# A change to a kernel

A Trainium2 kernel in Tile for eight cores. Each change is traced through the code before it is run; then its result is given, and at the end why.

## The inputs

From the reference program:

~~~python
D_MODEL = 1024
BATCH = 1
SEQ = 1024
DEPTH = 1
N_MEM = 256
D_MIX = D_MODEL
POOL_WIDTH = D_MIX // 2
POOL_WINDOWS = (2, 4, 8, 16)
POOL_GROUPS = len(POOL_WINDOWS)
POOL_GROUP_DIM = POOL_WIDTH // POOL_GROUPS
SGU_WIDTH = D_MIX - POOL_WIDTH
SGU_HEADS = 4
SGU_HEAD_DIM = SGU_WIDTH // SGU_HEADS
CHUNK = 128
D_IN_PROJ = POOL_WIDTH + 2 * SGU_WIDTH
XATTN_HEADS = 4
XATTN_HEAD_DIM = D_MODEL // XATTN_HEADS
D_FF = 2816
CONV_WIDTH = 3
EPS = 1e-6
kernel_name = "hybrid_pool_sgu_memxattn_convffn"
_drawn_inputs = setup_float32
def setup_float32(seed: int = 0) -> dict:
    key = jax.random.key(0)
    ks = jax.random.split(key, 24)
    f32 = jnp.float32
    n = lambda k, shape, s: (jax.random.normal(k, shape, f32) * s)
    gain = lambda k, shape: 1.0 + 0.05 * jax.random.normal(k, shape, f32)
    L = DEPTH
    return {
        "x": jax.random.normal(ks[0], (BATCH, SEQ, D_MODEL), f32),
        "mem": jax.random.normal(ks[1], (BATCH, N_MEM, D_MODEL), f32),
        "norm_mix_g": gain(ks[2], (L, D_MODEL)),
        "w_in": n(ks[3], (L, D_MODEL, D_IN_PROJ), D_MODEL ** -0.5),
        "pool_w": n(ks[4], (L, POOL_GROUPS, POOL_GROUP_DIM, POOL_GROUP_DIM), POOL_GROUP_DIM ** -0.5),
        "pool_scale": 1.0 + 0.1 * jax.random.normal(ks[5], (L, POOL_WIDTH), f32),
        "sgu_g": gain(ks[6], (L, SGU_WIDTH)),
        "sgu_w": n(ks[7], (L, SGU_HEADS, CHUNK, CHUNK), CHUNK ** -0.5),
        "sgu_b": 1.0 + 0.05 * jax.random.normal(ks[8], (L, SGU_HEADS, CHUNK), f32),
        "w_out": n(ks[9], (L, D_MIX, D_MODEL), D_MIX ** -0.5),
        "norm_xattn_g": gain(ks[10], (L, D_MODEL)),
        "mem_norm_g": gain(ks[11], (L, D_MODEL)),
        "wq": n(ks[12], (L, D_MODEL, D_MODEL), D_MODEL ** -0.5),
        "wk": n(ks[13], (L, D_MODEL, D_MODEL), D_MODEL ** -0.5),
        "wv": n(ks[14], (L, D_MODEL, D_MODEL), D_MODEL ** -0.5),
        "wo": n(ks[15], (L, D_MODEL, D_MODEL), D_MODEL ** -0.5),
        "norm_ffn_g": gain(ks[16], (L, D_MODEL)),
        "w_up": n(ks[17], (L, D_MODEL, 2 * D_FF), D_MODEL ** -0.5),
        "conv_w": n(ks[18], (L, CONV_WIDTH, 2 * D_FF), CONV_WIDTH ** -0.5),
        "conv_b": n(ks[19], (L, 2 * D_FF), 0.02),
        "w_down": n(ks[20], (L, D_FF, D_MODEL), D_FF ** -0.5),
        "final_norm_g": gain(ks[21], (D_MODEL,)),
    }
def setup_float32(seed=0):
    import zlib
    import numpy as np
    out = dict(_drawn_inputs(seed))
    spreads = {}
    factors = {'sgu_g': 4.086,
     'sgu_b': 3.144,
     'norm_xattn_g': 8.0,
     'mem_norm_g': 8.0,
     'conv_b': 27.457,
     'norm_ffn_g': 8.0}
    for name, (base, spread) in spreads.items():
        noise = np.random.default_rng([zlib.crc32(name.encode()), seed]).standard_normal(out[name].shape)
        drawn = base * np.exp(spread * noise) if base else spread * noise
        out[name] = __import__('jax').numpy.asarray(drawn.astype(out[name].dtype))
    for name, factor in factors.items():
        out[name] = (out[name] * factor).astype(out[name].dtype)
    return out
def setup_inputs():
    return {k: jnp.asarray(v).astype(jnp.bfloat16) for k, v in setup_float32(0).items()}
~~~

## The kernel

This version passes the check below. Lines that stand in the diff are not repeated here, as marked.

~~~python
import numpy as np
from concourse import bass, mybir
from concourse.libnrt import (
    PhysicalAddress,
    get_dma_mask_from_physical,
    logical_to_physical_core_id,
)
F16 = mybir.dt.float16
BF = mybir.dt.bfloat16
F32 = mybir.dt.float32
ALU = mybir.AluOpType
ACTF = mybir.ActivationFunctionType
AX = mybir.AxisListType
EPS = 1e-6
POOL_WINDOWS = (2, 4, 8, 16)
HALO = 16
NF = 704
def input_shard_spec():
    quarter = ("core_b", "hbm")
    return {
        "wk": (None, None, quarter),
        "wv": (None, None, quarter),
        "w_down": (None, quarter, None),
    }
def band_table():
    out = np.zeros((2, HALO + 128, 4, 128), np.float32)
    t = np.arange(128)
    for first in (0, 1):
        for g, w in enumerate(POOL_WINDOWS):
            count = np.minimum(t + 1, w) if first == 0 else np.full(128, w)
            for s in range(-HALO, 128):
                if first == 0 and s < 0:
                    continue
                inside = (t - s >= 0) & (t - s < w)
# ... lines 35 to 46 stand in the diff
        self.base = arm.logical - self.rank
        self.arm = arm
    def phys(self, r):
        return logical_to_physical_core_id(
            self.base + r, self.arm.node_id_4, trn_type="TRN2"
        )
    def mask(self, r):
        return get_dma_mask_from_physical(self.arm.pa.phys, self.phys(r))
    def dst(self, ap, r, sem):
        pa = PhysicalAddress.from_phys(self.phys(r))
        return bass.Dst(ap, rid=pa.rid, pnc=pa.pnc, write_sem=sem.sem)
    def group(self):
        g = self.rank // 4 * 4
        return [g + i for i in range(4)]
    def split_masks(self, ranks, per):
        taken, out = 0, []
        for r in ranks:
            free = self.mask(r) & ~taken
            mine = [e for e in range(16) if free >> e & 1][:per]
            assert len(mine) == per
            m = sum(1 << e for e in mine)
            taken |= m
            out.append(m)
        return out
def kernel(tc, ins, outs):
    nc = tc.nc
    with (
        tc.tile_pool(name="sb", bufs=1) as sb,
        tc.psum_pool(name="ps", bufs=6) as ps,
        tc.psum_pool(name="psh", bufs=1) as psh,
    ):
        with tc.manual_schedule():
            build(tc, nc, ins, outs[0], sb, ps, psh)
def build(tc, nc, ins, out, sb, ps, psh):
    V, A, P, T, S = nc.vector, nc.scalar, nc.gpsimd, nc.tensor, nc.sync
    def tile(shape, dt, name):
        return sb.tile(shape, dt, name=name, tag=name)
# ... lines 84 to 90 stand in the diff
        return ps.tile([128, 512 if dt == F32 else 1024], dt, name=name, tag="b")
    def mm(o, l, r, start, stop, **k):
        T.matmul(o, l, r, start=start, stop=stop, skip_group_check=True, **k)
    def copy(i, o, in_):
        if i % 2:
            A.activation(out=o, in_=in_, func=ACTF.Copy)
        else:
            V.tensor_copy(out=o, in_=in_)
    def flat(ap):
# ... lines 100 to 108 stand in the diff
    pid = S.partition_id()
    x_sb = tile([128, 1024], BF, "x_sb")
    xh_sb = tile([HALO, 1024], BF, "xh_sb")
    S.dma_start(out=x_sb[:], in_=ins["x"][0, bass.ds(pid * 128, 128), :])
    w_in = tile([128, 8, 1536], BF, "w_in")
    w_in_d = ins["w_in"][0].rearrange("(k p) n -> p k n", p=128)
    def load_w_in(c):
        for h in range(2):
            ks, cs = slice(4 * h, 4 * h + 4), slice(512 * c, 512 * c + 512)
            S.dma_start(out=w_in[:, ks, cs], in_=w_in_d[:, ks, cs])
    load_w_in(2)
    S.dma_start(
        out=xh_sb[:], in_=ins["x"][0, bass.ds((pid + 7) % 8 * 128 + (128 - HALO), HALO), :]
# ... lines 122 to 137 stand in the diff
    P.memset(sgb[:], 0.0)
    P.dma_start(out=sgb[0:1, :], in_=ins["sgu_b"][0:1].rearrange("o h t -> o (h t)"))
    band = tile([128, 512], F16, "band")
    bandh = tile([HALO, 512], F16, "bandh")
    ppid = P.partition_id()
    first = (ppid + 7) // 8
    band_v = band_d[:, :, :, :].rearrange("f s g t -> f s (g t)")
    P.dma_start(out=band[:], in_=band_v[bass.ds(first, 1), HALO:, :].rearrange("f s n -> (f s) n"))
# ... lines 146 to 153 stand in the diff
    wv = tile([128, 8, 256], BF, "wv")
    S.dma_start(out=wk[:], in_=ins["wk"][0].rearrange("(k p) n -> p k n", p=128))
    S.dma_start(out=wv[:], in_=ins["wv"][0].rearrange("(k p) n -> p k n", p=128))
    w_out = tile([128, 8, 1024], BF, "w_out")
    w_out_d = ins["w_out"][0].rearrange("(k p) n -> p k n", p=128)
    for h in (2, 3, 0, 1):
        S.dma_start(out=w_out[:, 2 * h : 2 * h + 2, :], in_=w_out_d[:, 2 * h : 2 * h + 2, :])
    wq = tile([128, 8, 1024], BF, "wq")
    wq_d = ins["wq"][0].rearrange("(k p) n -> p k n", p=128)
    for h in range(4):
        cs = slice(256 * h, 256 * h + 256)
        S.dma_start(out=wq[:, :, cs], in_=wq_d[:, :, cs])
    wo = tile([128, 8, 1024], BF, "wo")
    wo_d = ins["wo"][0].rearrange("(k p) n -> p k n", p=128)
# ... lines 168 to 231 stand in the diff
        V.memset(ones[:], 1.0)
        mean = tile([128, 128], BF, "mean")
        V.memset(mean[:], 1.0 / 1024)
        eps = tile([128, 1], F32, "eps")
        V.memset(eps[:], EPS)
        def bc(col, n):
            k = col.shape[1]
            return col.unsqueeze(2).to_broadcast([128, k, n])
        def inv_sqrt(o, x, scale=1.0):
            A.activation(out=o, in_=x, func=ACTF.Ln, scale=scale, bias=eps[0 : o.shape[0], :])
            A.activation(out=o, in_=o, func=ACTF.Exp, scale=-0.5)
        def rms_rows(x, rows, nm, eng):
            ss = tile([128, 1], F32, nm + "_ss")
            junk = tmp([128, 1024], BF, nm + "_sq", "junk", 2)
            if eng == "act":
                A.activation(out=junk[0:rows, :], in_=x, func=ACTF.Square, accum_out=ss[0:rows, :])
            else:
                V.scalar_tensor_tensor(
                    out=junk[0:rows, :], in0=x, scalar=1.0, in1=x, op0=ALU.mult, op1=ALU.mult,
                    accum_out=ss[0:rows, :],
                )
# ... lines 253 to 276 stand in the diff
        for h in range(2):
            V.tensor_tensor(
                out=xnT[:, 4 * h : 4 * h + 4, :],
                in0=tp[:, 512 * h : 512 * h + 512].rearrange("p (k t) -> p k t", k=4),
                in1=bc(g_mix[:, 4 * h : 4 * h + 4], 128),
                op=ALU.mult,
            )
        xnh = half([HALO, 1024], "xnh")
        rsh = rms_rows(xh_sb[:], HALO, "xh", "dve")
        A.preload_act_table(ACTF.Gelu)
        V.tensor_scalar(
            out=xnh[:], in0=xh_sb[:], scalar1=rsh[0:HALO, :], scalar2=None, op0=ALU.mult
        )
        xnhT = tile([128, 8, HALO], F16, "xnhT")
        def halo_transposes():
            tph = bank(F16, "xhtp")
            for k in range(8):
                T.transpose(
                    tph[:, HALO * k : HALO * k + HALO],
                    xnh[:, 128 * k : 128 * k + 128],
                    ident[0:HALO, 0:HALO],
                )
            V.tensor_tensor(
                out=xnhT[:],
                in0=tph[:, 0 : 8 * HALO].rearrange("p (k t) -> p k t", k=8),
                in1=bc(g_mix, HALO),
                op=ALU.mult,
            )
        wT = tile([128, 512], BF, "wT")
        def spatial_weights():
            wtp = bank(name="wtp")
            for h in range(4):
                mm(wtp[:, 128 * h : 128 * h + 128], sgw[:, h, :], ident, h == 0, h == 3)
            V.tensor_tensor(
                out=wT[:].rearrange("p (h t) -> p h t", h=4),
                in0=wtp[:].rearrange("p (h t) -> p h t", h=4),
                in1=mask.unsqueeze(1).to_broadcast([128, 4, 128]),
                op=ALU.mult,
            )
        vps = bank(name="v")
        for k in range(8):
            mm(vps[:], xnT[:, k, :], w_in[:, k, 1024:1536], k == 0, k == 7)
        v = full([128, 512], "v")
# ... lines 320 to 325 stand in the diff
        V.bn_aggr(out=mv[:], in_=st[:])
        ups = bank(name="u")
        for k in range(8):
            for j in range(4):
                mm(
                    ups[:, 128 * j : 128 * j + 128],
                    w_in[:, k, 512 + 128 * j : 640 + 128 * j],
                    xnT[:, k, :],
                    j == 0 and k == 0,
                    k == 7,
                )
# ... lines 337 to 342 stand in the diff
        V.tensor_scalar(
            out=vc[:], in0=v[:], scalar1=mv[:, 0:1], scalar2=rstd[:], op0=ALU.subtract, op1=ALU.mult
        )
        vn = tile([128, 512], F16, "vn")
        V.tensor_tensor(out=vn[:], in0=vc[:], in1=sgg[:], op=ALU.mult)
        pps = bank(name="p")
        for k in range(8):
            mm(pps[:], xnT[:, k, :], w_in[:, k, 0:512], k == 0, k == 7)
        p_sb = tile([128, 512], F16, "p_sb")
        A.activation(out=p_sb[:], in_=pps[:], func=ACTF.Copy)
        phps = bank(name="ph")
        for k in range(8):
            mm(phps[0:HALO, :], xnhT[:, k, :], w_in[:, k, 0:512], k == 0, k == 7)
        ph_sb = tile([HALO, 512], F16, "ph_sb")
        A.activation(out=ph_sb[:], in_=phps[0:HALO, :], func=ACTF.Copy)
        y = tile([128, 8, 128], F16, "y")
        zps = bank(name="z")
        mm(zps[:], ones[:], sgb[:], True, False)
        for h in range(4):
            cs = slice(128 * h, 128 * h + 128)
            mm(zps[:, cs], vn[:, cs], wT[:, cs], False, True)
        V.tensor_tensor(out=flat(y[:, 4:8, :]), in0=u[:], in1=zps[:], op=ALU.mult)
        dps = bank(name="d")
        for g in range(4):
            cs = slice(128 * g, 128 * g + 128)
            mm(dps[:, cs], p_sb[:, cs], band[:, cs], g == 0, False)
        for g in range(4):
            cs = slice(128 * g, 128 * g + 128)
            mm(dps[:, cs], ph_sb[:, cs], bandh[:, cs], False, True)
        d_sb = tile([128, 512], F16, "d_sb")
        V.tensor_copy(out=d_sb[:], in_=dps[:])
# ... lines 374 to 382 stand in the diff
                T.transpose(
                    mtp[:, 128 * k : 128 * k + 128], memn[:, 128 * k : 128 * k + 128], ident
                )
            V.tensor_tensor(
                out=memT[:, :, 128 * m : 128 * m + 128],
                in0=mtp[:].rearrange("p (k t) -> p k t", k=8),
                in1=bc(g_mem, 128),
                op=ALU.mult,
            )
        mem_norm(0)
        yps = bank(name="yp")
        for g in range(4):
            cs = slice(128 * g, 128 * g + 128)
            mm(yps[:, cs], plw[:, g, :], d_sb[:, cs], g == 0, True)
        V.tensor_tensor(
            out=y[:, 0:4, :],
            in0=yps[:].rearrange("p (g t) -> p g t", g=4),
            in1=bc(p_scale, 128),
# ... lines 401 to 407 stand in the diff
                mm(
                    kps[:, 256 * dblk : 256 * dblk + 256],
                    wk[:, k, 128 * dblk : 128 * dblk + 128],
                    memT[:, k, :],
                    dblk == 0 and k == 0,
                    k == 7,
                )
        A.activation(out=kv[:, 0:512], in_=kps[:], func=ACTF.Copy)
        vvps = bank(name="vv")
        for m in range(2):
            for k in range(8):
                mm(
                    vvps[:, 256 * m : 256 * m + 256],
                    memT[:, k, 128 * m : 128 * m + 128],
                    wv[:, k, :],
                    m == 0 and k == 0,
                    k == 7,
# ... lines 425 to 434 stand in the diff
        wup = tmp([128, 8, 1408], BF, "wup", "w_in", 1)
        wup_d = ins["w_up"][0].rearrange("(k p) n -> p k n", p=128)
        for h in range(2):
            ks = slice(4 * h, 4 * h + 4)
            S.dma_start(out=wup[:, ks, 0:704], in_=wup_d[:, ks, bass.ds(c4 * NF, 704)])
            S.dma_start(
                out=wup[:, ks, 704:768], in_=wup_d[:, ks, bass.ds(c4 * NF + 2816 + 640, 64)]
            )
            S.dma_start(out=wup[:, ks, 768:1408], in_=wup_d[:, ks, bass.ds(c4 * NF + 2816, 640)])
        wdn = tmp([128, 6, 1024], BF, "wdn", "w_out", 1)
        P.memset(wdn[64:128, 5, :], 0.0)
        S.dma_start(
            out=wdn[:, 0:5, :], in_=ins["w_down"][0, 0:640, :].rearrange("(k p) n -> p k n", p=128)
        )
        S.dma_start(out=wdn[0:64, 5, :], in_=ins["w_down"][0, 640:704, :])
        def norm_T(nm, g, dst_half):
            sq = tmp([128, 8, 128], BF, nm + "_sq", "junk", 2)
            hg = tmp([128, 8, 128], F32, nm + "_hg", "hg", 1)
            sps = bank(name=nm + "_ss")
            for h in range(2):
                ks = slice(4 * h, 4 * h + 4)
                A.activation(out=sq[:, ks, :], in_=hT[:, ks, :], func=ACTF.Square)
                V.tensor_tensor(
                    out=hg[:, ks, :], in0=hT[:, ks, :], in1=bc(g[:, ks], 128), op=ALU.mult
                )
            for k in range(8):
                mm(sps[:, 0:128], mean[:], sq[:, k, :], k == 0, k == 7)
            r = tile([128, 128], F32, nm + "_r")
            inv_sqrt(r[:], sps[:, 0:128])
            for h in range(2):
                V.tensor_tensor(
                    out=dst_half(h),
                    in0=hg[:, 4 * h : 4 * h + 4, :],
                    in1=r[:].unsqueeze(1).to_broadcast([128, 4, 128]),
                    op=ALU.mult,
                )
        xq = half([128, 8, 128], "xq")
        norm_T("na", g_att, lambda h: xq[:, 4 * h : 4 * h + 4, :])
        qT = tile([128, 8, 128], F16, "qT")
        mx = tile([128, 4], F32, "mx")
        nm = tile([128, 4], F32, "nm")
        sm = tile([128, 4], F32, "sm")
        rsum = tile([128, 4], F32, "rsum")
        e = half([128, 4, 256], "e")
        pr = half([128, 4, 256], "pr")
        prT = tile([128, 8, 128], F16, "prT")
        oT = tile([128, 8, 128], F16, "oT")
        def queries(hd):
            qps = bank(name="q")
            for k in range(8):
                for j in range(2):
                    jj = 2 * hd + j
                    mm(
                        qps[:, 128 * j : 128 * j + 128],
                        wq[:, k, 128 * jj : 128 * jj + 128],
                        xq[:, k, :],
                        j == 0 and k == 0,
                        k == 7,
                    )
            A.activation(
                out=flat(qT[:, 2 * hd : 2 * hd + 2, :]), in_=qps[:, 0:256], func=ACTF.Copy
            )
        def softmax(hd):
            sps = bank(name="s")
            for dblk in range(2):
                mm(
                    sps[:, 0:256],
                    qT[:, 2 * hd + dblk, :],
                    kv_all[:, hd, 256 * dblk : 256 * dblk + 256],
                    dblk == 0,
                    dblk == 1,
                )
            one = slice(hd, hd + 1)
            V.reduce_max(out=mx[:, one], in_=sps[:, 0:256], axis=AX.X)
            V.tensor_scalar(
                out=nm[:, one], in0=mx[:, one], scalar1=-1.0 / 16, scalar2=None, op0=ALU.mult
            )
            A.activation(
# ... lines 513 to 518 stand in the diff
            )
        def transpose_probs(hd):
            ptp = bank(F16, "ptp")
            for m in range(2):
                T.transpose(
                    ptp[:, 128 * m : 128 * m + 128], pr[:, hd, 128 * m : 128 * m + 128], ident
                )
            V.tensor_copy(out=flat(prT[:, 2 * hd : 2 * hd + 2, :]), in_=ptp[:, 0:256])
        def values(hd):
            ops = bank(name="o")
            for dblk in range(2):
                for m in range(2):
                    at = 512 + 256 * m + 128 * dblk
                    mm(
                        ops[:, 128 * dblk : 128 * dblk + 128],
                        kv_all[:, hd, at : at + 128],
                        prT[:, 2 * hd + m, :],
                        dblk == 0 and m == 0,
                        m == 1,
                    )
            V.tensor_copy(out=flat(oT[:, 2 * hd : 2 * hd + 2, :]), in_=ops[:, 0:256])
        for i in range(7):
            if i < 4:
                queries(i)
            if 0 <= i - 1 < 4:
                softmax(i - 1)
            if 0 <= i - 2 < 4:
                transpose_probs(i - 2)
            if 0 <= i - 3 < 4:
                hd = i - 3
# ... lines 549 to 554 stand in the diff
        for h in range(2):
            group_gather(
                flat(xo[h][:]), lambda c: xf[h][:, c, :], (s_x0, s_x1)[h], xf[h][:]
            )
        tail = tile([128, 16], F16, "tail")
        for h in range(2):
            V.tensor_copy(
                out=tail[:, 8 * h : 8 * h + 8].rearrange("p (k t) -> p k t", k=4),
                in_=xo[h][:, :, 126:128],
            )
# ... lines 565 to 582 stand in the diff
        for h in range(2):
            hps = bank(name="h2")
# ... lines 585 to 591 stand in the diff
        V.tensor_copy(out=cv[:], in_=cps[:, 0:44])
        def wcols(b):
            if b < 5:
                return slice(128 * b, 128 * b + 128)
            if b < 10:
                return slice(768 + 128 * (b - 5), 896 + 128 * (b - 5))
            return slice(640, 768)
        def coef(t, b):
            return cv[:, 11 * t + b : 11 * t + b + 1]
        acts = [tile([128, 512], BF, f"act{b}") for b in range(6)]
        V.memset(acts[5][64:128, :], 0.0)
        def up_half(b, bp, h):
            for k in range(4 * h, 4 * h + 4):
                mm(
                    bp[:],
                    wup[:, k, wcols(b)],
                    xf[h][:, :, 128 * (k % 4) : 128 * (k % 4) + 128],
                    k == 0,
                    k == 7,
                )
        fix = tile([128, 11, 2], F32, "fix")
        def halo():
            halo_ps = bank(name="hal")
            for b in range(11):
                for k in range(8):
                    mm(
                        halo_ps[:, 2 * b : 2 * b + 2],
                        wup[:, k, wcols(b)],
                        xfh[:, 2 * k : 2 * k + 2],
                        b == 0 and k == 0,
                        k == 7,
                    )
            hal = tile([128, 11, 2], F32, "hal")
            V.tensor_copy(out=hal[:].rearrange("p b t -> p (b t)"), in_=halo_ps[:, 0:22])
            fix1 = tile([128, 11], F32, "fix1")
# ... lines 627 to 637 stand in the diff
                op0=ALU.mult, op1=ALU.add,
            )
            V.scalar_tensor_tensor(
                out=acc[:, 2:512], in0=bp[:, 0:510], scalar=coef(0, b), in1=acc[:, 2:512],
# ... lines 642 to 741 stand in the diff
~~~

## The check

Each version is built for the chip and then run in the instruction-level simulator with its race detector on. The run must end, and the outputs must be finite and agree with the reference within bounds. A version can fail by a data race, a semaphore race, a deadlock, NaN or inf, wrong values, a read of memory that it has not written, or a refusal by the build. The simulator fills memory that was never written with NaN and refuses most reads of bytes that still belong to an earlier tile. Tile gives a tile its slot at its first write; tiles of one tag take their slots in the order in which the code first writes them, while other ready work may be reordered; a deadlock over slots is found when the kernel is built. The race detector takes semaphore waits and drains, with what follows from them, as order. Queue order serves between TensorE's matmuls and transposes, except in the row-tile case below; on another engine it does not order a compute instruction's write after an earlier compute instruction's read, whatever the distance. It also counts as data races, when nothing orders them, two engines on one PSUM bank and 32-partition quadrant, reads included; two matmuls from different row tiles of one tiling mode into one bank and quadrant; and two Pool instructions in which different Q7 cores both read or both write the same 16 partitions, the cores being counted from each operand's start partition. A wait on an engine's compute instruction covers its earlier compute instructions. Most reads of SBUF or PSUM bytes last written under another tensor's name are refused, padding included.

## Change 1, to the kernel above

~~~diff
--- before.py
+++ after.py
@@ -35,12 +35,13 @@
                 out[first, s + HALO, g, :] = inside / count - (t == s)
     return out.astype(np.float16)
 def const_table():
-    out = np.zeros((128, 128 + 128 + 32), np.float16)
+    out = np.zeros((128, 128 + 128 + 224 + 128 + 128), np.float16)
+    p = np.arange(128)
     out[:, 0:128] = np.eye(128)
     out[:, 128:256] = np.triu(np.ones((128, 128)))
-    for p in range(128):
-        out[p, 256 + p % 32] = 1.0
-    return out
+    out[p, 256 + 96 + p % 32] = 1.0
+    out[:, 480:608] = (p[:, None] % 32 == p[None] % 32) / 1024
+    return out[:, :608]
 class Peers:
     def __init__(self, arm):
         self.rank = arm.logical % 8
@@ -84,7 +85,7 @@
     def tmp(shape, dt, name, tag, bufs):
         return sb.tile(shape, dt, name=name, tag=tag, bufs=bufs)
     def half(shape, name, dt=F16):
-        return tmp(shape, dt, name, "half", 5)
+        return tmp(shape, dt, name, "half", 4)
     def full(shape, name):
         return tmp(shape, F32, name, "full", 6)
     def bank(dt=F32, name="bank"):
@@ -100,9 +101,15 @@
         return ap.rearrange("p k t -> p (k t)")
     const_d = nc.inline_tensor(const_table(), name="const_tab")
     band_d = nc.inline_tensor(band_table(), name="band_tab")
-    cst = tile([128, 288], F16, "cst")
+    cst = tile([128, 608], F16, "cst")
+    gm = tile([8, 128], BF, "gm")
+    A.dma_start(out=gm[:], in_=ins["norm_mix_g"][0, :].rearrange("(k p) -> k p", p=128))
     A.dma_start(out=cst[:], in_=const_d[:, :])
-    ident, mask, sel = cst[:, 0:128], cst[:, 128:256], cst[:, 256:288]
+    ident, mask = cst[:, 0:128], cst[:, 128:256]
+    def sel(q):
+        return cst[:, 352 - 32 * q : 480 - 32 * q]
+    sgw = tile([128, 4, 128], BF, "sgw")
+    A.dma_start(out=sgw[:], in_=ins["sgu_w"][0].rearrange("h t s -> t h s"))
     def ln_exp_tables():
         A.preload_act_table_set("natural_log_exp_and_others")
     ln_exp_tables()
@@ -122,16 +129,14 @@
     )
     load_w_in(1)
     load_w_in(0)
-    vecs = tile([36, 128], BF, "vecs")
-    for i, n in enumerate(("norm_mix_g", "norm_xattn_g", "mem_norm_g", "norm_ffn_g")):
+    vecs = tile([28, 128], BF, "vecs")
+    for i, n in enumerate(("norm_xattn_g", "mem_norm_g", "norm_ffn_g")):
         P.dma_start(
             out=vecs[8 * i : 8 * i + 8, :], in_=ins[n][0, :].rearrange("(k p) -> k p", p=128)
         )
     P.dma_start(
-        out=vecs[32:36, :], in_=ins["pool_scale"][0, :].rearrange("(k p) -> k p", p=128)
+        out=vecs[24:28, :], in_=ins["pool_scale"][0, :].rearrange("(k p) -> k p", p=128)
     )
-    sgw = tile([128, 4, 128], BF, "sgw")
-    P.dma_start(out=sgw[:], in_=ins["sgu_w"][0].rearrange("h t s -> t h s"))
     sgg = tile([128, 512], BF, "sgg")
     P.dma_start(out=sgg[:], in_=ins["sgu_g"][0, :].partition_broadcast(128))
     sgb = tile([128, 512], BF, "sgb")
@@ -146,8 +151,6 @@
     P.dma_start(out=bandh[:], in_=band_v[bass.ds(first, 1), :HALO, :].rearrange("f s n -> (f s) n"))
     plw = tile([128, 4, 128], BF, "plw")
     P.dma_start(out=plw[:], in_=ins["pool_w"][0].rearrange("g c d -> c g d"))
-    gfin = tile([128, 1024], BF, "gfin")
-    P.dma_start(out=gfin[:], in_=ins["final_norm_g"][:].partition_broadcast(128))
     mem_sb = tile([128, 2, 1024], BF, "mem_sb")
     S.dma_start(out=mem_sb[:], in_=ins["mem"][0].rearrange("(m p) d -> p m d", p=128))
     wk = tile([128, 8, 256], BF, "wk")
@@ -168,64 +171,77 @@
     for h in range(4):
         S.dma_start(out=wo[:, 2 * h : 2 * h + 2, :], in_=wo_d[:, 2 * h : 2 * h + 2, :])
     c4 = pid % 4
+    pc4 = ppid % 4
     cvec = tile([44, 128], BF, "cvec")
     cw, cb = ins["conv_w"][0], ins["conv_b"]
     for t in range(4):
         src = cw[t : t + 1, :] if t < 3 else cb[0:1, :]
         for base, off in ((0, 0), (5, 2816)):
-            S.dma_start(
+            P.dma_start(
                 out=cvec[11 * t + base : 11 * t + base + 5, :],
-                in_=src[:, bass.ds(c4 * NF + off, 640)].rearrange("o (b p) -> (o b) p", p=128),
+                in_=src[:, bass.ds(pc4 * NF + off, 640)].rearrange("o (b p) -> (o b) p", p=128),
             )
         for hf, off in ((0, 640), (1, 2816 + 640)):
-            S.dma_start(
+            P.dma_start(
                 out=cvec[11 * t + 10 : 11 * t + 11, 64 * hf : 64 * hf + 64],
-                in_=src[:, bass.ds(c4 * NF + off, 64)],
-            )
+                in_=src[:, bass.ds(pc4 * NF + off, 64)],
+            )
+    gfin = tile([128, 256], BF, "gfin")
+    for q in range(4):
+        P.dma_start(
+            out=gfin[32 * q : 32 * q + 32, :],
+            in_=ins["final_norm_g"][256 * q : 256 * q + 256].partition_broadcast(32),
+        )
     kv_all = tile([128, 4, 1024], F16, "kv_all")
     xf = [tile([128, 4, 512], F16, f"xf{i}") for i in range(2)]
     xfh = tile([128, 16], F16, "xfh")
     P.memset(xfh[:], 0.0)
-    h2r = tile([128, 1024], BF, "h2r")
     rb = [tile([128, 1024], BF, f"rb{j}") for j in range(4)]
-    fin = [tile([128, 2, 1024], BF, f"fin{j}") for j in range(4)]
+    fin = [tile([128, 8, 256], BF, f"fin{j}") for j in range(4)]
     for j in range(4):
         P.memset(fin[j][:], 0.0)
-    shared = [kv_all, *xf, xfh, h2r, *rb, *fin]
+    shared = [kv_all, *xf, xfh, *rb, *fin]
     with tc.collective(
-        replica_groups=[list(range(8))], shared_outs=[t[:] for t in shared], sems=13
+        replica_groups=[list(range(8))], shared_outs=[t[:] for t in shared], sems=14
     ) as cc:
         s_kv, s_x0, s_x1, s_xh, s_h2 = cc.sems[:5]
-        s_rb, s_fin = cc.sems[5:9], cc.sems[9:13]
+        s_rb, s_fin, s_sent = cc.sems[5:9], cc.sems[9:13], cc.sems[13]
+        sent = [0] * 8
         def arms():
             for arm in tc.SwitchCoreId([mybir.EngineType.Pool]):
                 yield Peers(arm)
+        def send(p, transfers):
+            cc.remote_dma_fused(
+                [
+                    bass.RemoteDMATransfer(dma_engine_mask=m, srcs=[src], dsts=[dst])
+                    for m, src, dst in transfers
+                ],
+                local_sem=s_sent,
+            )
+            union = 0
+            for m, _, _ in transfers:
+                union |= m
+            sent[p.rank] += bin(union).count("1")
         def group_gather(src, dst_of, sem, dst):
             for p in arms():
                 ranks = p.group()
-                cc.remote_dma_fused(
+                send(
+                    p,
                     [
-                        bass.RemoteDMATransfer(
-                            dma_engine_mask=m,
-                            srcs=[src],
-                            dsts=[p.dst(dst_of(p.rank % 4), r, sem)],
-                        )
+                        (m, src, p.dst(dst_of(p.rank % 4), r, sem))
                         for r, m in zip(ranks, p.split_masks(ranks, 4))
-                    ]
+                    ],
                 )
             cc.wait_inc(sem, 16, acquire=[dst])
         def group_scatter_rows(src, dst, sem):
             for p in arms():
                 ranks, c = p.group(), p.rank % 4
-                cc.remote_dma_fused(
+                send(
+                    p,
                     [
-                        bass.RemoteDMATransfer(
-                            dma_engine_mask=m,
-                            srcs=[src[32 * i : 32 * i + 32, :]],
-                            dsts=[p.dst(dst[32 * c : 32 * c + 32, :], r, sem)],
-                        )
+                        (m, src[32 * i : 32 * i + 32, :], p.dst(dst[32 * c : 32 * c + 32, :], r, sem))
                         for i, (r, m) in enumerate(zip(ranks, p.split_masks(ranks, 4)))
-                    ]
+                    ],
                 )
             cc.wait_inc(sem, 16, acquire=[dst[:]])
         ones = tile([128, 128], BF, "ones")
@@ -253,24 +269,26 @@
             rs = tile([128, 1], F32, nm + "_rs")
             inv_sqrt(rs[0:rows, :], ss[0:rows, :], 1.0 / 1024)
             return rs
+        quarter_mean = tile([128, 128], F32, "quarter_mean")
+        zero = tile([128, 512], BF, "zero")
+        V.memset(zero[:], 0.0)
+        def warm(ps_tile, n):
+            for _ in range(n):
+                mm(ps_tile[:], zero[:, 0:128], zero[:], True, True)
+        gps = bank(name="gps")
+        warm(gps, 7)
+        mm(gps[:, 0:8], gm[:], ident[0:8, 0:8], True, True)
+        g_mix = tile([128, 8], F32, "g_mix")
+        V.tensor_copy(out=g_mix[:], in_=gps[:, 0:8])
         xn = half([128, 1024], "xn")
         rs = rms_rows(x_sb[:], 128, "x", "act")
         V.tensor_scalar(out=xn[:], in0=x_sb[:], scalar1=rs[:], scalar2=None, op0=ALU.mult)
         hT = psh.tile([128, 8, 128], F32, name="hT", tag="h")
         for j in range(8):
             mm(hT[:, j, :], x_sb[:, 128 * j : 128 * j + 128], ident, j % 4 == 0, False)
-        vps = bank(name="vps")
-        mm(vps[:, 0:36], vecs[:], ident[0:36, 0:36], True, True)
-        gv = tile([128, 36], F32, "gv")
-        V.tensor_copy(out=gv[:], in_=vps[:, 0:36])
-        g_mix, g_att, g_mem, g_ffn, p_scale = (
-            gv[:, 0:8],
-            gv[:, 8:16],
-            gv[:, 16:24],
-            gv[:, 24:32],
-            gv[:, 32:36],
-        )
         xnT = tile([128, 8, 128], F16, "xnT")
+        wps = bank(name="warm")
+        warm(wps, 3)
         tp = bank(F16, "xtp")
         for k in range(8):
             T.transpose(tp[:, 128 * k : 128 * k + 128], xn[:, 128 * k : 128 * k + 128], ident)
@@ -320,6 +338,13 @@
         A.activation(out=v[:], in_=vps[:], func=ACTF.Gelu)
         halo_transposes()
         spatial_weights()
+        vps = bank(name="vps")
+        mm(vps[:, 0:28], vecs[:], ident[0:28, 0:28], True, True)
+        gv = tile([128, 28], F32, "gv")
+        V.tensor_copy(out=gv[:], in_=vps[:, 0:28])
+        g_att, g_mem, g_ffn, p_scale = (
+            gv[:, 0:8], gv[:, 8:16], gv[:, 16:24], gv[:, 24:28],
+        )
         st = tile([128, 6], F32, "st")
         V.bn_stats(out=st[:], in_=v[:])
         mv = tile([128, 2], F32, "mv")
@@ -337,6 +362,7 @@
         u = full([128, 512], "u")
         A.activation(out=u[:], in_=ups[:], func=ACTF.Gelu)
         ln_exp_tables()
+        rsm = [rms_rows(mem_sb[:, m, :], 128, f"mem{m}", ("act", "dve")[m]) for m in range(2)]
         rstd = tile([128, 1], F32, "rstd")
         inv_sqrt(rstd[:], mv[:, 1:2])
         vc = full([128, 512], "vc")
@@ -374,9 +400,8 @@
         memT = tile([128, 8, 256], F16, "memT")
         def mem_norm(m):
             memn = half([128, 1024], "memn")
-            rsm = rms_rows(mem_sb[:, m, :], 128, f"mem{m}", "act")
             V.tensor_scalar(
-                out=memn[:], in0=mem_sb[:, m, :], scalar1=rsm[:], scalar2=None, op0=ALU.mult
+                out=memn[:], in0=mem_sb[:, m, :], scalar1=rsm[m][:], scalar2=None, op0=ALU.mult
             )
             mtp = bank(F16, f"mtp{m}")
             for k in range(8):
@@ -401,7 +426,11 @@
             op=ALU.mult,
         )
         mem_norm(1)
-        kv = half([128, 1024], "kv")
+        def project_into_hT(w, rhs, ks, last):
+            order = [(k, j) for j in range(8) for k in ks] if last else [(k, j) for k in ks for j in range(8)]
+            for k, j in order:
+                mm(hT[:, j, :], w[:, k, 128 * j : 128 * j + 128], rhs[:, k, :], False, last and k == ks[-1])
+        kv = tile([128, 1024], F16, "kv")
         kps = bank(name="k")
         for dblk in range(2):
             for k in range(8):
@@ -425,10 +454,6 @@
                 )
         A.activation(out=kv[:, 512:1024], in_=vvps[:], func=ACTF.Copy)
         group_gather(kv[:], lambda c: kv_all[:, c, :], s_kv, kv_all[:])
-        def project_into_hT(w, rhs, ks, last):
-            order = [(k, j) for j in range(8) for k in ks] if last else [(k, j) for k in ks for j in range(8)]
-            for k, j in order:
-                mm(hT[:, j, :], w[:, k, 128 * j : 128 * j + 128], rhs[:, k, :], False, last and k == ks[-1])
         for ks in ((4, 5), (6, 7), (0, 1)):
             project_into_hT(w_out, y, ks, False)
         project_into_hT(w_out, y, (2, 3), True)
@@ -513,6 +538,8 @@
                 out=e[:, hd, :], in_=sps[:, 0:256], func=ACTF.Exp, bias=nm[:, one],
                 scale=1.0 / 16, accum_out=sm[:, one],
             )
+        def normalise(hd):
+            one = slice(hd, hd + 1)
             V.reciprocal(out=rsum[:, one], in_=sm[:, one])
             V.tensor_scalar(
                 out=pr[:, hd, :], in0=e[:, hd, :], scalar1=rsum[:, one], scalar2=None, op0=ALU.mult
@@ -549,6 +576,8 @@
                 project_into_hT(wo, oT, (2 * hd, 2 * hd + 1), hd == 3)
             if 0 <= i - 2 < 4:
                 values(i - 2)
+            if 0 <= i - 1 < 4:
+                normalise(i - 1)
         xo = [tile([128, 4, 128], F16, f"xo{h}") for h in range(2)]
         norm_T("nf", g_ffn, lambda h: xo[h][:])
         A.preload_act_table(ACTF.Silu)
@@ -565,18 +594,17 @@
         for p in arms():
             if p.rank == 3:
                 ranks = [4, 5, 6, 7]
-                cc.remote_dma_fused(
+                send(
+                    p,
                     [
-                        bass.RemoteDMATransfer(
-                            dma_engine_mask=m, srcs=[tail[:]], dsts=[p.dst(xfh[:], r, s_xh)]
-                        )
+                        (m, tail[:], p.dst(xfh[:], r, s_xh))
                         for r, m in zip(ranks, p.split_masks(ranks, 2))
-                    ]
+                    ],
                 )
             if p.rank >= 4:
                 cc.wait_inc(s_xh, 2, acquire=[xfh[:]])
         h2b = half([128, 8, 128], "h2b")
-        h2t = half([128, 1024], "h2t", BF)
+        h2t = tile([128, 1024], BF, "h2t")
         for h in range(2):
             ks = slice(4 * h, 4 * h + 4)
             copy(h + 1, h2b[:, ks, :], hT[:, ks, :])
@@ -585,7 +613,6 @@
             for j in range(4):
                 mm(hps[:, 128 * j : 128 * j + 128], h2b[:, 4 * h + j, :], ident, j == 0, True)
             copy(h, h2t[:, 512 * h : 512 * h + 512], hps[:])
-        group_scatter_rows(h2t, h2r, s_h2)
         cps = bank(name="cps")
         mm(cps[:, 0:44], cvec[:], ident[0:44, 0:44], True, True)
         cv = tile([128, 44], F32, "cv")
@@ -627,11 +654,12 @@
             V.tensor_tensor(out=fix[:], in0=hal[:], in1=bc(cv[:, 0:11], 2), op=ALU.mult)
             V.tensor_tensor(out=fix1[:], in0=hal[:, :, 1], in1=cv[:, 11:22], op=ALU.mult)
             V.tensor_tensor(out=fix[:, :, 0], in0=fix[:, :, 0], in1=fix1[:], op=ALU.add)
-        def conv(b, bp):
+        def conv(b, bp, between):
             acc = full([128, 512], "acc")
             A.activation(
                 out=acc[:], in_=bp[:], func=ACTF.Identity, bias=coef(3, b), scale=coef(2, b)
             )
+            between()
             V.tensor_tensor(out=acc[:, 0:2], in0=acc[:, 0:2], in1=fix[:, b, :], op=ALU.add)
             V.scalar_tensor_tensor(
                 out=acc[:, 1:512], in0=bp[:, 0:511], scalar=coef(1, b), in1=acc[:, 1:512],
@@ -642,100 +670,101 @@
                 op0=ALU.mult, op1=ALU.add,
             )
             return acc
-        def mixed(bp):
-            m_acc = conv(10, bp)
-            m_val = full([64, 512], "m_val")
-            V.tensor_copy(out=m_val[:], in_=m_acc[64:128, :])
-            m_sil = full([64, 512], "m_sil")
-            A.activation(out=m_sil[:], in_=m_acc[0:64, :], func=ACTF.Silu)
-            V.tensor_tensor(out=acts[5][0:64, :], in0=m_sil[:], in1=m_val[:], op=ALU.mult)
-        def gate(b, bp):
-            ga = conv(b, bp)
-            sil = full([128, 512], "sil")
-            A.activation(out=sil[:], in_=ga[:], func=ACTF.Silu)
-            return sil
-        def value(b, bp, sil):
-            va = conv(5 + b, bp)
-            V.tensor_tensor(out=acts[b][:], in0=sil[:], in1=va[:], op=ALU.mult)
+        gates = {}
+        def product(b, x, y):
+            n = x.shape[0]
+            to = acts[b][0:n, :].rearrange("p (j c i) -> p c j i", j=4, c=4)
+            x, y = (z.rearrange("p (c j i) -> p c j i", j=4, c=4) for z in (x, y))
+            V.tensor_tensor(out=to, in0=x, in1=y, op=ALU.mult)
+        def after(b, acc):
+            def mixed():
+                m_val = full([64, 512], "m_val")
+                V.tensor_copy(out=m_val[:], in_=acc[64:128, :])
+                m_sil = full([64, 512], "m_sil")
+                A.activation(out=m_sil[:], in_=acc[0:64, :], func=ACTF.Silu)
+                product(5, m_sil[:], m_val[:])
+            def gate():
+                gates[b] = full([128, 512], "sil")
+                A.activation(out=gates[b][:], in_=acc[:], func=ACTF.Silu)
+            def value():
+                product(b - 5, gates[b - 5][:], acc[:])
+            return mixed if b == 10 else gate if b < 5 else value
         start = (10, 0, 5, 1)
         bps = {b: bank(name="up") for b in start}
         for b in start:
             up_half(b, bps[b], 0)
         halo()
-        sil = None
         for b in start:
             up_half(b, bps[b], 1)
-        mixed(bps[10])
-        value(0, bps[5], gate(0, bps[0]))
-        sil = gate(1, bps[1])
-        for b in (6, 2, 7, 3, 8, 4, 9):
-            bp = bank(name="up")
-            up_half(b, bp, 0)
-            up_half(b, bp, 1)
-            if b < 5:
-                sil = gate(b, bp)
-            else:
-                value(b - 5, bp, sil)
+        rest = lambda: None
+        for b in start + (6, 2, 7, 3, 8, 4, 9):
+            if b not in start:
+                bps[b] = bank(name="up")
+                up_half(b, bps[b], 0)
+                up_half(b, bps[b], 1)
+            rest = after(b, conv(b, bps[b], rest))
+        rest()
         ln_exp_tables()
         order = [5, 0, 1, 2, 3, 4]
-        def down(j):
-            part = half([128, 1024], "part", BF)
-            for h in range(2):
-                dp = bank(name="dn")
-                for i, b in enumerate(order):
-                    mm(
-                        dp[:],
-                        acts[b][:, 128 * j : 128 * j + 128],
-                        wdn[:, b, 512 * h : 512 * h + 512],
-                        i == 0,
-                        i == 5,
-                    )
-                copy(h, part[:, 512 * h : 512 * h + 512], dp[:])
-            group_scatter_rows(part, rb[j], s_rb[j])
+        V.tensor_copy(out=quarter_mean[:], in_=cst[:, 480:608])
+        stage = tmp([128, 4, 1280], BF, "stage", "wq", 1)
+        def down(j, h):
+            part = stage[:, j, 0:1024]
+            dp = bank(name="dn")
+            for i, b in enumerate(order):
+                mm(
+                    dp[:],
+                    acts[b][:, 128 * j : 128 * j + 128],
+                    wdn[:, b, 512 * h : 512 * h + 512],
+                    i == 0,
+                    i == 5,
+                )
+            copy(h, part[:, 512 * h : 512 * h + 512], dp[:])
+            if h == 1:
+                group_scatter_rows(part, rb[j], s_rb[j])
         def finish(j):
-            fss = sb.tile([32, 2], F32, name="fss", tag="fss", bufs=2)
-            fps = [bank(name="f") for _ in range(2)]
-            junk = sb.tile([32, 512], BF, name="fsq", tag="fsq", bufs=2)
-            for h in range(2):
-                cs = slice(512 * h, 512 * h + 512)
-                mm(fps[h][0:32, :], ident[:, 32 * j : 32 * j + 32], h2r[:, cs], True, False)
-                mm(fps[h][0:32, :], sel, rb[j][:, cs], False, True)
-                A.activation(
-                    out=junk[:], in_=fps[h][0:32, :], func=ACTF.Square, accum_out=fss[:, h : h + 1]
-                )
-            fr = sb.tile([32, 1], F32, name="fr", tag="fr", bufs=2)
-            V.tensor_tensor(out=fr[:], in0=fss[:, 0:1], in1=fss[:, 1:2], op=ALU.add)
-            inv_sqrt(fr[:], fr[:], 1.0 / 1024)
-            fo = sb.tile([32, 1024], BF, name="fo", tag="fo", bufs=2)
-            for h in range(2):
-                cs = slice(512 * h, 512 * h + 512)
-                V.scalar_tensor_tensor(
-                    out=fo[:, cs], in0=fps[h][0:32, :], scalar=fr[:], in1=gfin[0:32, cs],
-                    op0=ALU.mult, op1=ALU.mult,
-                )
+            fps = bank(name="f")
+            for q in range(4):
+                cs = slice(256 * q, 256 * q + 256)
+                mm(fps[:, 0:256], sel(q)[32 * j : 32 * j + 32, :], h2t[32 * j : 32 * j + 32, cs], q == 0, False)
+            for q in range(4):
+                cs = slice(256 * q, 256 * q + 256)
+                mm(fps[:, 0:256], sel(q), rb[j][:, cs], False, q == 3)
+            junk = sb.tile([128, 256], BF, name="fsq", tag="fsq", bufs=2)
+            ssq = sb.tile([128, 1], F32, name="ssq", tag="ssq", bufs=2)
+            A.activation(out=junk[:], in_=fps[:, 0:256], func=ACTF.Square, accum_out=ssq[:])
+            return fps, ssq
+        def finish2(j, fps, ssq):
+            mps = bank(name="m")
+            mm(mps[:, 0:1], quarter_mean[:], ssq[:], True, True)
+            fr = sb.tile([128, 1], F32, name="fr", tag="fr", bufs=2)
+            inv_sqrt(fr[:], mps[:, 0:1])
+            fo = stage[:, j, 1024:1280]
+            V.scalar_tensor_tensor(
+                out=fo, in0=fps[:, 0:256], scalar=fr[:], in1=gfin[:], op0=ALU.mult, op1=ALU.mult
+            )
             for p in arms():
-                c, g = p.rank % 4, p.rank // 4
-                cc.remote_dma_fused(
-                    [
-                        bass.RemoteDMATransfer(
-                            dma_engine_mask=p.mask(0),
-                            srcs=[fo[:]],
-                            dsts=[p.dst(fin[j][32 * c : 32 * c + 32, g, :], 0, s_fin[j])],
-                        )
-                    ]
-                )
+                send(p, [(p.mask(0), fo, p.dst(fin[j][:, p.rank, :], 0, s_fin[j]))])
                 if p.rank == 0:
                     n = sum(
                         bin(get_dma_mask_from_physical(p.phys(r), p.phys(0))).count("1")
                         for r in range(8)
                     )
                     cc.wait_inc(s_fin[j], n, acquire=[fin[j][:]])
-            S.dma_start(
-                out=out[0].rearrange("(g t p) d -> t p g d", g=2, t=4)[j],
-                in_=fin[j][:],
-            )
-        down(0)
-        for j in range(1, 4):
-            down(j)
-            finish(j - 1)
-        finish(3)
+            rows = out[0].rearrange("(s t i) (q d) -> t q i s d", s=8, t=4, q=4)
+            for q in range(4):
+                eng = (S, A)[q % 2]
+                eng.dma_start(out=rows[j, q], in_=fin[j][32 * q : 32 * q + 32])
+        down(0, 0)
+        down(0, 1)
+        down(1, 0)
+        down(1, 1)
+        for j in range(4):
+            sums = finish(j)
+            if j < 2:
+                down(j + 2, 0)
+            finish2(j, *sums)
+            if j < 2:
+                down(j + 2, 1)
+        for p in arms():
+            cc.wait_inc(s_sent, sent[p.rank], block_collective=True)
~~~

### Trace

1. Hunks in order.
 - `const_table`: width 608; selector at columns 352–383, a `/1024` block at 480–607.
 - `half`: 5 slots to 4.
 - `cst` grows; `gm` is new; `sel` becomes a function; `sgw` moves to the A queue.
 - `vecs` shrinks to 28 rows; `gfin` becomes [128, 256], filled per quarter; `cvec` loads move to P.
 - `h2r` is removed; `fin` is [128, 8, 256]; 14 semaphores; `send` counts into `s_sent`.
 - `zero`, `warm`, `gps`, `g_mix` and `quarter_mean` are new; the `vps` transposes move later; `rsm` moves up.
 - `kv` and `h2t` get their own tags; `normalise` is split off.
 - `conv` takes `between`; `product` permutes columns; `stage` lies in tag `wq`.
 - `finish`/`finish2` use 128 partitions; final stores go from S and A; a last wait is added.

2. Selector. `out[p, 352 + p % 32] = 1`. `sel(q)` starts at column 352−32q, so its column m holds 1 where m = 32q + p%32. For q=0 it is columns 352–479, with ones at m=0–31. For q=3 it is columns 256–383, with ones at m=96–127. Columns 256–351 and 384–479 are zero, and the block at 480 is never reached. Each quarter fills its own 32 output partitions and adds zero elsewhere.

3. Row permutation. `product` writes column 128j+32c+i of `acts` from column 128c+32j+i, for instance c=1, j=2, i=0: token 192 goes to column 288. `down(2, h)` takes columns 256–383, so that token is row 32 of the part. `group_scatter_rows` sends rows 32–63 to the group's member 1, whose own tokens 64–95 these are, and lands them at `dst[32 * c]` for sender c. `finish(2)` adds `h2t[64:96]`, the same tokens. The sums match for j=0 and j=3 likewise. The output operand has three free dimensions (32×4, 128×4, 1×32), and the Trainium skill's DVE state page gives the tensor-tensor layout three 3-D patterns, partitions being counted separately.

4. Output. `fo` row 32q+i holds token 32j+i, columns 256q onward. It lands in `fin[j][:, rank, :]`. `rows[j, q]` is [i, s, d] = [32, 8, 256], the shape of `fin[j][32q:32q+32]`. `gfin` rows 32q onward hold gains 256q onward. `quarter_mean` sums the four partitions equal modulo 32 and divides by 1024, exact in fp16; it is copied to fp32 before `finish2(0)`. The norm is right.

5. Do the matmuls of `finish` break the row-tile rule? For j=3, the first four take K=32 at partitions 96–127 for both operands, legal starts by the TensorE page (0/32/64/96). All four use one row tile, so queue order serves. The next four have K=128, a different tiling mode; the detector's collision rule names row tiles of one mode. `dps` already mixes K=128 with K=16 in one bank and passes. A different j uses a different bank tile, and a reused slot is first released by its readers on A and V. Only q=0 has start=True; M=128 covers all four quadrants, so the bits are cleared once and later writes add.

6. `gps`: seven K=128 products, then K=8 with start=True into columns 0–7, which are what V reads. `gm` rows 0–7 come whole from one DMA. `wps` is never read, which only frees its slot early. `zero` is set before both. `vecs` has 24+4=28 rows, all loaded. `bc(g_mix, HALO)` now receives the tile itself where it used to get a slice. Whether a tile offers `unsqueeze` is not settled by any printed line; `rearrange` on a tensor is ordinary usage, so this stays a residual doubt about the build.

7. Slots of `half`: xn, xnh, memn, memn, xq, e, pr, h2b. With four slots, xq takes xn's, e takes xnh's, pr and h2b take the memn slots. Every earlier holder's last reader precedes in the code, so no cycle forms. `pr[:, hd]` is written in trip hd+1 and transposed in trip hd+2; head 3 is normalised at i=4 and transposed at i=5.

8. Slots of `full`: v, u, vc, acc10, acc0 and m_val take the six; m_sil, acc5, sil0, acc1, acc6, sil1 and acc2 follow in that order, each on a slot whose holder is last read earlier: v, vc and u before the conv part, acc10, m_val and m_sil by `mixed`, emitted inside `conv(0)`, and acc0 by `gate` inside `conv(5)`. The releases lie earlier in code. `gates[1]` is set inside `conv(6)` and used inside `conv(2)`.

9. PSUM: the tail writes dn ×4, f, dn, m, dn, f. `f` is held over one `dn` and `m`, out of six slots. In the conv part four `up` banks plus `hal` make five. No cycle.

10. Remote sources. Without the old reuse of `part`, `fo` and `kv` under a rotating tag, does anything overwrite a buffer in flight? `kv`, `h2t` and `xo` have own tags; `stage` gives each j its own 1024+256 columns, and it takes the slot of `wq` only after `queries(3)`. Nothing rewrites a sent byte. `h2r` goes with its `s_h2` wait; `h2t` is now read locally under ordinary dependencies.

11. Cross-core waits. Pool on each core: send 0, wait rb0, send 1, wait rb1, send fin0, rank 0 waits fin0, send 2. fin0 from other ranks needs only sends 0 and 1, which rank 0 has issued already. The A-queue store on rank 0 blocks A until fin0 lands, but A's copies of parts 0 and 1 come earlier. Parts 2 and 3 repeat the pattern.

12. `s_sent`: masks from `split_masks` are disjoint, so popcount of the union equals the sum per transfer; single-transfer sends agree too. Each gather adds 16, rank 3's tail adds 8, each `fin` send its mask. The total is waited once at the end, so no intermediate value is ambiguous. If the builder ran more than one arm per rank, the total would be too high, but eight cores give eight ranks.

13. Space per partition: half −2048, h2r −2048, gfin −1536, old fo/fsq −5120, against kv +2048, h2t +2048, zero +1024, cst +640, quarter_mean +512 and small tiles. It shrinks. P's `cvec` DMAs use `pc4` from P's own register.

14. No fault follows from the printed lines. The riskiest new access is the K=32 read at `h2t[32 * j : 32 * j + 32, cs]` followed by K=128 into one bank, closed by the single row tile per bank and the change of mode. Next are the `s_sent` total and the `bc(g_mix, HALO)` call. The forecast is a pass.

Verdict before the run: it passes the check (chance of passing: 73 in 100).

### Result

The version deadlocked.

~~~text
concourse.bass_interp.DeadlockException: Deadlock detected!
 Core 5 deadlocked waiting for Sem97 (barrier_Pool_Activation_PE_DVE_SP_release), sem=0 is_ge 1 in instruction I-18156
 Core 5 deadlocked waiting for Sem97 (barrier_Pool_Activation_PE_DVE_SP_release), sem=0 is_ge 1 in instruction I-18158
~~~

## Trying a fix

Two engines of core 5 stand at `Sem97`, the barrier's release, at 0 of 1 in I-18156 and I-18158, so another engine never arrives; the message does not name it. Likely it is Pool, whose last act is `cc.wait_inc(s_sent, sent[p.rank], block_collective=True)`. `sent` has eight entries, but `arm.logical % 8`, `self.base` and `node_id_4` imply arms for further chips or nodes. The build traces every arm, so `sent[p.rank] +=` adds the sends of every arm of one rank, while a core executes one arm only. With two such arms, rank 5 would wait for 2·(3·16 + 4·16) = 224 plus `fin` counts, of which half arrive. One repair is to keep one total per arm; the arm's place in the switch is distinct whatever its ids are.

~~~diff
--- before.py
+++ after.py
@@ -207,8 +207,10 @@
         s_kv, s_x0, s_x1, s_xh, s_h2 = cc.sems[:5]
         s_rb, s_fin, s_sent = cc.sems[5:9], cc.sems[9:13], cc.sems[13]
-        sent = [0] * 8
+        sent = {}
         def arms():
-            for arm in tc.SwitchCoreId([mybir.EngineType.Pool]):
-                yield Peers(arm)
+            for slot, arm in enumerate(tc.SwitchCoreId([mybir.EngineType.Pool])):
+                p = Peers(arm)
+                p.slot = slot
+                yield p
         def send(p, transfers):
             cc.remote_dma_fused(
@@ -222,5 +224,5 @@
             for m, _, _ in transfers:
                 union |= m
-            sent[p.rank] += bin(union).count("1")
+            sent[p.slot] = sent.get(p.slot, 0) + bin(union).count("1")
         def group_gather(src, dst_of, sem, dst):
             for p in arms():
@@ -768,3 +770,3 @@
                 down(j + 2, 1)
         for p in arms():
-            cc.wait_inc(s_sent, sent[p.rank], block_collective=True)
+            cc.wait_inc(s_sent, sent[p.slot], block_collective=True)
~~~

Each arm now waits for just the engines that its own sends name, so the wait can end. The key assumes that every switch lists its arms in the same order. The number of arms is inferred, not printed; if there are only eight, the patch changes nothing and the deadlock returns. A second risk is that `local_sem` counts something other than one per engine of the union, which the first fault would have hidden. No buffer or semaphore is added. Chance of passing: 71 in 100.

The patched version passed the check.

The pass confirms the inferred arms: with one arm per rank the patch would leave every total as it was, and the deadlock would have stayed. It also shows that the totals of one arm are reached. How many arms share a rank stays open, and the patched version was not run on a chip. The patch cures the fault and gives up nothing: all sends and the final wait remain. No other printed counter is summed over arms.

## Why change 1 failed

The deciding rule is that Python state outlives an arm while the build traces it, but a core runs one arm only. Since `s_sent` counts a core's own sends, the total that an arm waits for on it must be summed from that arm's own sends alone. `cc.wait_inc` executes nothing by default; `block_collective=True` makes it a Pool wait.

Before the change no count was carried from one arm to another: every count was fixed or, as `n` is, computed afresh inside its arm, and `cc.remote_dma_fused` had no `local_sem`. On a chip the semaphore would stay short too: the Trainium skill's hang page lists an unsatisfiable semaphore wait as a usual cause (not run).

The trace in hindsight. Step 12 reached the place and closed it wrongly: "eight cores give eight ranks". It assumed one arm per rank because eight cores run. Arms are what the builder traces, not the cores that run. `Peers` points to the difference: with logical ids 0 to 7 only, `self.rank = arm.logical % 8` would change nothing and `self.base = arm.logical - self.rank` would always be 0, yet `self.base + r` feeds `phys(r)`. That pointed to arms of other placements folding onto one rank, exactly the "too high" case the step itself named.

Step 11 also errs: "wait rb0" and "rank 0 waits fin0" are no Pool waits. By default `cc.wait_inc` itself holds no engine; here later uses of the `acquire=` buffers, and the end of the kernel, wait for the count. Its conclusion about those waits survives, since the same lines stand in the patched version. The doubt of step 6 over `bc(g_mix, HALO)` is settled for the build: the patched version keeps the call.

To carry over. When a Python counter of a core's own sends is summed while tracing the arms of a core switch and then used as the count of a wait, check that its key is unique per arm: a key folded by `% 8` adds up counts that one core never receives. Without `block_collective=True` too, a count that never arrives would be waited for at the end of the kernel.
